# A change to a kernel

A Trainium2 kernel in raw Bass. Each change is traced through the code before it is run; then its result is given, and at the end why.

## The inputs

From the reference program:

~~~python
D_MODEL = 1024
BATCH = 1
SEQ = 256
DEPTH = 2
HEAD_DIM = 64
GROUP_W = D_MODEL // 4
MIX_W = 4 * GROUP_W
DIFF_HEADS = GROUP_W // HEAD_DIM
DIFF_QK_DIM = HEAD_DIM // 2
CONV_W = GROUP_W
CONV_KERNEL = 31
GMLP_HEADS = GROUP_W // HEAD_DIM
GMLP_W = GROUP_W
CHUNK = 128
FOX_HEADS = GROUP_W // HEAD_DIM
FOX_W = GROUP_W
D_FF = ((8 * D_MODEL // 3 + 127) // 128) * 128
Q_BLOCK = 128
N_MOD = 9
EPS = 1e-6
NEG_INF = -1e30
DIFF_Q0 = 0
DIFF_K0 = DIFF_Q0 + DIFF_HEADS * 2 * DIFF_QK_DIM
DIFF_V0 = DIFF_K0 + DIFF_HEADS * 2 * DIFF_QK_DIM
CONV0 = DIFF_V0 + DIFF_HEADS * HEAD_DIM
GMLP0 = CONV0 + 2 * CONV_W
FOX_Q0 = GMLP0 + 2 * GMLP_W
FOX_K0 = FOX_Q0 + FOX_W
FOX_V0 = FOX_K0 + FOX_W
FOX_F0 = FOX_V0 + FOX_W
IN_COLS = FOX_F0 + FOX_HEADS
DIL_GROUPS = ((128, 1), (512, 4), (2048, 16))
HEADS_PER_DIL_GROUP = 4
N_HEADS_A = HEADS_PER_DIL_GROUP * len(DIL_GROUPS)
N_HEADS_B = 6
N_HEADS_C = 6
N_HEADS = N_HEADS_A + N_HEADS_B + N_HEADS_C
MIX_WIDTH = N_HEADS * HEAD_DIM
def setup_inputs(seed=0):
    out = dict(first_inputs(seed))
    for name, value in second_inputs(seed + 1).items():
        if name != "x":
            out[name + "_2"] = value
    return out
def setup_inputs(seed=0):
    import zlib
    import numpy as np
    out = dict(_drawn_inputs(seed))
    spreads = {}
    factors = {'diff_qk_g': 7.763,
     'diff_out_g': 5.028,
     'conv_b': 7.022,
     'conv_norm_g': 5.49,
     'conv_norm_b': 8.0,
     'gmlp_norm_g': 8.0,
     'gmlp_norm_b': 8.0,
     'gmlp_bs': 3.074,
     'fox_qk_g': 8.0}
    for name, (base, spread) in spreads.items():
        noise = np.random.default_rng([zlib.crc32(name.encode()), seed]).standard_normal(out[name].shape)
        drawn = base * np.exp(spread * noise) if base else spread * noise
        out[name] = jnp.asarray(drawn.astype(out[name].dtype))
    for name, factor in factors.items():
        out[name] = (out[name] * factor).astype(out[name].dtype)
    return out
~~~

## The kernel

This version passes the check below. Parts that the changes do not touch are left out, as marked.

~~~python
from contextlib import ExitStack
import math
import numpy as np
import concourse.bass as bass
from concourse import mybir
F32 = mybir.dt.float32
F32R = mybir.dt.float32r
ALU = mybir.AluOpType
ACT = mybir.ActivationFunctionType
AX = mybir.AxisListType
P = 128
D = 1024
S = 256
L = 2
KT = D // P
# ... lines 16 to 24 left out
RING = 4
SCW = 384
# ... lines 27 to 40 left out
    at, parts = {}, []
    def put(name, a):
        at[name] = sum(p.shape[1] for p in parts)
# ... lines 44 to 63 left out
        for half in (0, 8):
# ... lines 65 to 77 left out
    before = (k < q).astype(np.float32)
    before = np.concatenate([before[:P, :], before[P:, P:]], axis=1)
# ... lines 80 to 96 left out
class Engine:
# ... lines 98 to 113 left out
    def step(self, mark=None, sem=None, by=1):
        s = sem or self.own
        self.count[s.name] = self.count.get(s.name, 0) + by
        if mark:
            self.plan.marks[self.part, mark] = (s.name, self.part, self.count[s.name])
        return by
# ... lines 120 to 124 left out
        return sum(self.old.totals.get((name, q), 0) for q in PARTS[:PARTS.index(part)]) + n
    def at(self, mark=None):
        if mark is None:
            return self._value(self.own.name, self.part, self.count.get(self.own.name, 0))
        if not self.old.marks:
            return 1
        for part in PARTS[PARTS.index(self.part)::-1]:
            if (part, mark) in self.old.marks:
                return self._value(*self.old.marks[part, mark])
        raise KeyError(mark)
# ... lines 135 to 139 left out
    def freed(self, phase, i, before=False):
        return self._chunks(phase, (START[phase] + i) // RING + (1 if before else 2),
                            CHUNKS["one"] // RING, CHUNKS["two"] // RING)
    def arrived(self, phase, i):
        n = START[phase] + i
        y = 2 if phase in TWO else 0
        loads = n // RING + 1 + (y if phase in TWO and n >= START["y"] else 0)
        return 16 * self._chunks(phase, loads, CHUNKS["one"] // RING, CHUNKS["two"] // RING + y)
# ... lines 148 to 152 left out
for _phases in (ONE, TWO):
    _at = 0
    for _name, _n in _phases.items():
        START[_name] = _at
        _at += _n
FF_PARTS = ((0, 6), (6, 6), (12, 5), (17, 5))
# ... lines 159 to 165 stand in the diff
        _at += (ONE if _part == "one" else TWO)[_name]
    SPLIT_CHUNKS[_part] = _at
    assert _at % 2 == 0
ADA_AT = {("f1in", p): 3 + p for p in range(1, 9)}
ADA_AT.update({("f1out", g): 12 + g for g in range(4)})
ADA_AT.update({("f2in", p): 15 + p for p in range(1, 7)})
# ... lines 172 to 180 left out
Z_UNITS = (("ca", (0, 1), 768, False), ("cg", (2, 3), 1024, False), ("dq", (4,), 0, False), ("dk", (5,), 256, False),
# ... lines 182 to 191 left out
Z2_BETWEEN = between_heads()
def slot_of(phase, i):
    return (START[phase] + i) % RING
def split_slot(phase, i):
    return (SPLIT_START[phase] + i) % 2
def k_tiles(phase, i):
    if phase in ("f1out", "f2out"):
# ... lines 199 to 204 left out
def halves(phase, i):
    n = k_tiles(phase, i)[1]
    return (0, (n + 1) // 2), ((n + 1) // 2, n // 2)
# ... lines 208 to 211 left out
        self.name, self.kind, self.maps, self.out_tile, self.half = name, kind, maps, out_tile, half
HEADS_ONE = [Head(f"d{h}", "diff", [(4 * (h // 2) + 2 * (h % 2) + c, h // 2, h // 2, "causal") for c in range(2)],
                  h // 2, h % 2) for h in range(4)]
HEADS_ONE += [Head(f"x{h}", "fox", [(h, h // 2, h // 2, "causal")], h // 2, h % 2) for h in range(4)]
HEADS_TWO = [Head(f"a{j}", "soft", [(4 * g + j, (4 * g + j) // 2, (4 * g + j) // 2, f"window{g}") for g in range(3)],
                  j // 2, j % 2) for j in range(4)]
# ... lines 218 to 221 left out
ARENA = 20480 + 2 * 6 * SCW
def lag(heads, j):
    return 1 if len(heads[j].maps) == 3 else 2
STEPS_AFTER = 3
SLOTS = 6
# ... lines 227 to 229 left out
    last = {}
# ... lines 231 to 233 left out
        if kind in banks:
            kind, i = "bank", banks[kind][i]
        before = last.get((kind, i))
        last[kind, i] = frees
        return i, before
    for u, h in enumerate(heads):
        h.u, h.pair = u, u // 2
# ... lines 241 to 258 left out
def build(nc, dram, out, at, old):
    plan = Plan()
    with ExitStack() as ctx:
# ... lines 262 to 265 left out
        bank = ctx.enter_context(nc.psum_tensor("bank", [P, 8, 512], F32))
        ring = sb("ring", RING, 8, 256)
        w_hi, w_lo = sb("w_hi", 2, 8, 256, dtype=F32R), sb("w_lo", 2, 8, 256, dtype=F32R)
        h = sb("h", KT, S)
        hn, hn_lo = sb("hn", KT, S, dtype=F32R), sb("hn_lo", KT, S, dtype=F32R)
# ... lines 271 to 283 left out
        def rounded(name, start, *dims):
            assert start + int(np.prod(dims)) <= ARENA
            return nc.alloc_sbuf_tensor_at(name, [P, *dims], dtype=F32R, offset=arena_at + 4 * start)
        def view(start, *dims):
            n = int(np.prod(dims))
            assert start + n <= ARENA
            v = arena[:, start:start + n]
            names = " ".join(f"d{i}" for i in range(len(dims)))
            if len(dims) == 1:
                return v
            return v.rearrange(f"p ({names}) -> p {names}", **{f"d{i}": d for i, d in enumerate(dims[1:], 1)})
        act_tmp = view(ARENA - 1024, 2, 512)
# ... lines 296 to 305 left out
        tile1, turned1 = view(0, SLOTS, SCW), view(SLOTS * SCW, SLOTS, SCW)
# ... lines 307 to 315 left out
        qd, kd, vd, qf, kf, vf, mix, fa, fb, yp, cv, u_, vg, ft, od, cg, cd, qs, rr = place.values()
        rows = view(8192, L, P)
        rows_cw = view(8192 + 256, L, P)
        rows_ws = view(8192 + 512, L, 4, P)
        rows_n2 = view(8192 + 1536, P)
        rows_c = view(8192 + 1664, P)
        q2 = view(0, 24, S)
# ... lines 323 to 330 stand in the diff
        result, result_rows = view(0, KT, S), view(KT * S, 2, D)
        def tab(name, n=P, off=0):
            return const[:, at[name] + off:at[name] + off + n]
        ident, ones = tab("ident"), tab("ones")
        norm_total, norm_rstd = bank[:, 4, 0:S], bank[:, 4, S:2 * S]
        normed = bank[:, 5:7, 0:S]
        eps = tab("eps", 1)
        tensor_done, scalar_done = sem("tensor_done"), sem("scalar_done")
        vector_done, pool_done = sem("vector_done"), sem("pool_done")
        weights_used = sem("weights_used")
# ... lines 341 to 343 left out
        weights_free = [sem(f"weights_free_{i}") for i in range(RING)]
        weights_in = [sem(f"weights_in_{i}") for i in range(RING)]
# ... lines 346 to 362 left out
        def _(sp):
# ... lines 364 to 461 left out
            for layer in eng.layers("one"):
                ffn("f1", dram["ffn1_w_in"], dram["ffn1_w_out"], layer)
                for _, chunks, col, _ in Z_UNITS:
                    for j, i in enumerate(chunks):
                        nk = 8 // len(chunks)
# ... lines 467 to 470 left out
            for layer in eng.layers("two"):
                for _, chunks, col, _ in Z2_UNITS:
                    for j, i in enumerate(chunks):
                        nk = 8 // len(chunks)
# ... lines 475 to 482 left out
                for i in range(16):
                    k0, nk = DN_PARTS[i % 4]
# ... lines 485 to 491 left out
        def _(pool):
            eng = Engine(pool, pool_done, plan, old)
            def split(phase, i):
                r, q = slot_of(phase, i), split_slot(phase, i)
                for half, done in enumerate((weights_split, weights_free[r])):
                    k0, n = halves(phase, i)[half]
                    ks = slice(half * 4, half * 4 + n)
                    pool.wait_ge(weights_rounded, eng.split_chunk(phase, i) * 2 + half + 1)
# ... lines 500 to 510 stand in the diff
        @block.tensor
        def _(pe):
            eng = Engine(pe, tensor_done, plan, old)
            mm = pe.matmul
            for slot in weights_free:
                pe.sem_inc(slot, 1)
            pe.sem_inc(weights_used, eng.step(None, weights_used, 4))
            def turn(dst, src, mark=None):
                n = src.shape[0]
                i = pe.transpose(dst, src, ident[0:n, 0:n])
                if mark:
                    i.then_inc(tensor_done, eng.step(mark))
            def terms(out, w, w_lo, x, x_lo, token_major, start, stop):
                for i, (a, b) in enumerate(((w, x), (w, x_lo), (w_lo, x))):
                    if token_major:
                        a, b = b, a
                    last = mm(out, a, b, start=start and i == 0, stop=stop and i == 2)
                return last
            def half_ready(phase, i, half):
                if half == 0:
                    pe.wait_ge(weights_split, eng.split_chunk(phase, i) + 1)
                else:
                    pe.wait_ge(weights_free[slot_of(phase, i)], eng.freed(phase, i))
            def product(phase, chunks, outs, token_major=False, free=(), first=None, part=(0, 1)):
# ... lines 535 to 539 left out
                for i in chunks:
                    q = split_slot(phase, i)
                    for half, (k0, n) in enumerate(halves(phase, i)):
# ... lines 543 to 545 left out
                        steps = [(c, k) for k in range(n) for c in range(2)] if first \
                            else [(c, k) for c in range(2) for k in range(n)]
                        for c, k in steps:
                            ws, xs = cols(c)
                            kx, kw = k_tiles(phase, i)[0] + k0 + k, half * 4 + k
# ... lines 551 to 556 left out
            def out_product(phase, chunks, x, outs, done, free, last_x):
                total = sum(k_tiles(phase, i)[1] for i in chunks)
                for i in chunks:
# ... lines 560 to 562 left out
                    for half, (k0, n) in enumerate(halves(phase, i)):
                        half_ready(phase, i, half)
                        for c in range(2):
                            if i == chunks[0] and half == 0:
                                for by, mark in free[c:c + 1]:
                                    pe.wait_ge(by, eng.at(mark))
                            ws = slice(c * P, (c + 1) * P)
                            for k in range(n):
                                kx, kw = k_tiles(phase, i)[0] + k0 + k, half * 4 + k
                                last = terms(outs[c], w_hi[:, q, kw, ws], w_lo[:, q, kw, ws], x[:, kx, 0], x[:, kx, 1],
                                             False, kx == 0, kx == total - 1)
                            if c == 1:
                                last.then_inc(weights_used, eng.step(f"used {phase} {i}" if half else
# ... lines 576 to 598 stand in the diff
                pe.wait_ge(vector_done, eng.at(f"h {n}"))
                mm(norm_total, ones, square[:], start=False, stop=True) \
                    .then_inc(tensor_done, eng.step(f"sum {n}"))
            def ada_reduce(layer, c):
# ... lines 603 to 720 left out
            def attention(heads, q_of, tile, tt, filler):
                for i in range(len(heads) + STEPS_AFTER):
                    if i < len(heads):
                        scores(heads[i], *q_of(heads[i])[:2])
                    filler(i, 0)
                    if i < len(heads) and len(heads[i].maps) == 3:
                        scores(heads[i], *q_of(heads[i])[:2], maps=(2,))
                    filler(i, 1)
                    for j, hd in enumerate(heads):
                        if j + lag(heads, j) == i:
                            turned(hd, *q_of(hd)[:2], tile)
                    for j, hd in enumerate(heads):
                        if j + lag(heads, j) + 1 == i:
                            outputs(hd, q_of(hd)[2], tt,
                                    f"heads {heads[0].name} {hd.pair - 2}" if hd.pair >= 2 else None)
            for layer in eng.layers("one"):
# ... lines 737 to 787 left out
                def between(i, rest):
# ... lines 789 to 792 left out
                    if i == 5:
# ... lines 794 to 796 left out
                        last.then_inc(tensor_done, eng.step("conv mean"))
                    if i == 6:
                        pe.wait_ge(scalar_done, eng.at("conv squares"))
                        for j in range(2):
                            last = mm(bank[:, 1, 0:S], ones, cg[:, j, :], start=(j == 0), stop=(j == 1))
                        last.then_inc(tensor_done, eng.step("conv var"))
                    if i == 8:
                        pe.wait_ge(vector_done, eng.at("conv centred"))
# ... lines 805 to 817 stand in the diff
                norm_sum("z2")
                def freed_by(p):
                    i = Z2_UNITS[p][0]
                    return (vector_done, f"by cos {i}") if i in ROTARY else (scalar_done, f"z2 out {i}")
                def z2_unit(p, part=(0, 1)):
                    _, chunks, _, tm = Z2_UNITS[p]
                    b = (bank[:, p % 4] if p < BEFORE_HEADS else bank[:, p % 2]).rearrange("p (c s) -> p c s", c=2)
                    before = p - (4 if p <= BEFORE_HEADS else 2)
                    product("z2", chunks, (b[:, 0], b[:, 1]), token_major=tm, part=part,
                            free=(freed_by(before),) if before >= 0 and 0 in part else (),
# ... lines 828 to 839 left out
                pe.wait_ge(scalar_done, eng.at("z2 out 14"))
                pe.wait_ge(vector_done, eng.at("unseen in parts"))
                def filler(i, rest):
                    for p, half in Z2_BETWEEN[i][1:] if rest else Z2_BETWEEN[i][:1]:
                        z2_unit(p, (half,))
                    if not rest:
                        return
                    for unit, step in ((15, 5), (16, 9), (5, 11), (11, 11), (17, 13)):
# ... lines 848 to 877 stand in the diff
                    product("up", (i,), (b[:, 0], b[:, 1]), first=None if i else "up",
                            free=((parts_done, f"up split {i - 4}"),) if i >= 4 else ())
                for g in range(4):
                    out_product("dn", tuple(range(4 * g, 4 * g + 4)), up2,
                                (bank[:, 2 * (g % 2), 0:S], bank[:, 2 * (g % 2) + 1, 0:S]), f"dn out {g}",
                                ((vector_done, f"dn squares {2 * g - 4}"), (vector_done, f"dn squares {2 * g - 3}"))
# ... lines 884 to 886 left out
            for t in range(2):
                for k in range(KT):
                    pe.wait_ge(vector_done, eng.at(f"normed k final {k}"))
# ... lines 890 to 894 left out
        def _(act):
# ... lines 896 to 913 left out
            def round_half(phase, i, half):
                r, q = slot_of(phase, i), split_slot(phase, i)
                k0, n = halves(phase, i)[half]
                act.wait_ge(weights_used, eng.split_chunk(phase, i) * 2 + half + 1)
                f(w_hi[:, q, half * 4:half * 4 + n], ring[:, r, k0:k0 + n], ACT.Copy).then_inc(weights_rounded, 1)
            def round_chunk(phase, i):
                act.wait_ge(weights_in[slot_of(phase, i)], eng.arrived(phase, i))
                for half in range(2):
                    round_half(phase, i, half)
# ... lines 923 to 1003 left out
            def copies(hd, tile, tt):
                if hd.kind == "stick":
# ... lines 1006 to 1008 left out
                    f(tt[:, hd.ps[0][0]], bank[:, hd.sb[0][0], 0:SCW], ACT.Exp) \
                        .then_inc(scalar_done, eng.step(f"copied {hd.name} 0"))
                    return
                for m in range(len(hd.pb)):
                    act.wait_ge(tensor_done, eng.at(f"turned {hd.name} {m}"))
                    if hd.ps[m][1]:
# ... lines 1015 to 1021 stand in the diff
                    between(i)
                    for j, hd in enumerate(heads):
# ... lines 1024 to 1029 stand in the diff
            norm_root("f1")
            copy_row(1)
            round_chunk("f1in", 0)
            copy_row(3)
            for layer in eng.layers("one"):
# ... lines 1035 to 1075 left out
                act.wait_ge(weights_used, eng.at("used z 10"))
# ... lines 1077 to 1079 left out
                act.wait_ge(weights_used, eng.at("used z 11"))
                f(vg[:], bank[:, 1].rearrange("p (c s) -> p c s", c=2), ACT.Gelu_apprx_tanh) \
                    .then_inc(scalar_done, eng.step("gate gelu"))
                functions(ln_exp)
                act.wait_ge(vector_done, eng.at("gate stats"))
                f(small[:, 20:22], small[:, 16:20].rearrange("p (c b) -> p c b", c=2)[:, :, 1], ACT.Ln, bias=eps) \
                    .then_inc(scalar_done, eng.step())
# ... lines 1087 to 1093 stand in the diff
                    if i == 6:
                        act.wait_ge(tensor_done, eng.at("conv var"))
                        f(rstd[:], bank[:, 1, 0:S], ACT.Ln, bias=eps, scale=1.0 / 256) \
                            .then_inc(scalar_done, eng.step())
                        act.wait_ge(scalar_done, eng.at())
                        f(rstd[:], rstd[:], ACT.Exp, scale=-0.5).then_inc(scalar_done, eng.step("conv rstd"))
                    if i == 7:
                        act.wait_ge(vector_done, eng.at("heads d0 1"))
                        f(qs[:, 0], od[:].rearrange("p a s -> p (a s)"), ACT.Square) \
                            .then_inc(scalar_done, eng.step("od squares"))
                    if i == 8:
                        group_rstd("od", 0, 0, 64)
                        functions("silu_and_others")
                        act.wait_ge(vector_done, eng.at("conv normed"))
                        for j in range(2):
                            f(mix[:, 2 + j, :], cd[:, j, :], ACT.Silu,
# ... lines 1110 to 1116 stand in the diff
                ffn("f2")
            for layer in eng.layers("two"):
                ahead[0] = 0
                round_to("z2", 1)
                norm("z2")
                def copy_out(p):
                    i, chunks, _, _ = Z2_UNITS[p]
                    act.wait_ge(weights_used, eng.at(f"used z2 {chunks[-1]}"))
# ... lines 1125 to 1136 left out
                    if i == 11:
                        dst = k2[:, 10:12, :]
                    elif i < 18:
                        dst = v2[:, :, 256 * (i - 12):256 * (i - 11)]
                    else:
                        dst = gates[:, 2 * (i - 18):2 * (i - 17), :]
                    f(dst, b, ACT.Copy).then_inc(scalar_done, eng.step(f"z2 out {i}"))
                for p in range(BEFORE_HEADS):
                    round_to("z2", Z2_UNITS[p][1][-1] + 1)
                    copy_out(p)
                round_to("z2", BEFORE_HEADS + 3)
                def between(i):
# ... lines 1149 to 1166 stand in the diff
                for i in range(16):
                    act.wait_ge(weights_used, eng.at(f"used up {i}"))
                    if i >= 2:
                        act.wait_ge(vector_done, eng.at(f"up squared {i - 2}"))
                    f(act_tmp[:, i % 2], bank[:, i % 4], ACT.Relu).then_inc(relu_done, eng.step(f"up relu {i}", relu_done))
# ... lines 1172 to 1175 left out
                    act.wait_ge(vector_done, eng.at(f"up squared {i}"))
                    f(up2[:, 2 * i:2 * i + 2, 0, :], bank[:, i % 4].rearrange("p (c s) -> p c s", c=2), ACT.Copy) \
                        .then_inc(relu_done, eng.step(f"up hi {i}", relu_done))
# ... lines 1179 to 1189 left out
        def _(dve):
            eng = Engine(dve, vector_done, plan, old)
            tt, ts, stt = dve.tensor_tensor, dve.tensor_scalar, dve.scalar_tensor_tensor
# ... lines 1193 to 1362 left out
                            .then_inc(vector_done, eng.step(f"scaled {hd.name}" if m == n - 1 and j else None))
            def pair_out(heads, i, dst):
                hd = heads[i]
                if hd.half == 0:
# ... lines 1367 to 1375 stand in the diff
                    if j:
                        dve.wait_ge(vector_done, eng.at())
                    for i in range(2):
# ... lines 1379 to 1385 left out
                        ins.then_inc(vector_done, eng.step("conv out" if j == CONV_K - 1 and i else None))
                tap[0] += n
            def attention(heads, tile, dst, filler):
                for i in range(len(heads) + STEPS_AFTER):
                    three = i < len(heads) and len(heads[i].maps) == 3
                    if i < len(heads):
                        maxima(heads[i], tile, (0, 1) if three else (0, 1, 2))
                    for j, hd in enumerate(heads):
                        if j + 1 == i:
                            scaling(hd, tile)
                    if three:
                        maxima(heads[i], tile, (2,))
                    for j in range(len(heads)):
                        if j + lag(heads, j) + 1 == i:
                            pair_out(heads, j, dst)
                    filler(i)
            for layer in eng.layers("one"):
# ... lines 1403 to 1495 left out
                for k, op in ((0, ALU.mult), (1, ALU.add)):
                    i = tt(vg[:], vg[:], gain[:, k:k + 1].to_broadcast([P, 2, 256]), op)
                    i.then_inc(vector_done, eng.step("gate normed" if k else None))
                    if not k:
                        dve.wait_ge(vector_done, eng.at())
                for j in range(4):
                    dve.wait_ge(tensor_done, eng.at(f"mixed {j // 2}"))
                    r = slice(64 * (j % 2), 64 * (j % 2) + 64)
                    dst = mix[r, 4 + j // 2, :].rearrange("p (c t) -> p c t", c=2)
                    b = bank[:, j // 2].rearrange("p (a c s) -> p a c s", a=2, c=2)[r, j % 2]
                    bias = par[r, O_BS + (j // 2) * P:O_BS + (j // 2 + 1) * P].rearrange("p (o t) -> p o t", o=1)
                    tt(dst, b, bias.to_broadcast([64, 2, P]), ALU.add).then_inc(vector_done, eng.step())
# ... lines 1508 to 1514 stand in the diff
                            stt(cd[:, j, :], bank[:, 0, 0:S], -1.0 / 256, cv[:, j, :], ALU.mult, ALU.add) \
                                .then_inc(vector_done, eng.step("conv centred" if j else None))
                    if i == 7:
                        dve.wait_ge(scalar_done, eng.at("conv rstd"))
                        for j in range(2):
                            tt(cd[:, j, :], cd[:, j, :], rstd[:], ALU.mult) \
                                .then_inc(vector_done, eng.step("conv normed" if j else None))
                    if i == 9:
                        dve.wait_ge(scalar_done, eng.at("od rstd"))
# ... lines 1524 to 1531 stand in the diff
                        k = 2 * i + c
                        add_last_square("seven f2" if k == KT - 1 else None)
# ... lines 1534 to 1540 stand in the diff
                dve.wait_ge(vector_done, eng.at())
                scale_norm("f2", lambda k: col(der, 16 + k), 48)
                ffn("f2", 64, layer)
            for layer in eng.layers("two"):
                if layer == 0:
                    for dst, src in ((ident_r, "ident"), (unseen, "before_neg")):
                        dve.tensor_copy(dst[:], tab(src)).then_inc(vector_done, eng.step("unseen in parts"))
# ... lines 1548 to 1554 left out
                for n, i in enumerate(ROTARY):
# ... lines 1556 to 1564 left out
                    if i < 6:
                        dst = q2[:, 4 * i:4 * i + 4, :].rearrange("p (t a) s -> p t a s", a=2)
# ... lines 1567 to 1571 left out
                        for m in range(2):
                            ts(dst[:, 0:t, m], rot[:, 0:t], tab("in64_eighth", 1, m), None, ALU.mult) \
                                .then_inc(vector_done, eng.step(f"rotated {i}" if m else None))
                    else:
                        k0 = 2 * (i - 6)
                        if half:
                            dve.tensor_copy(k2[:, k0 + 1, :], src[:, 1]).then_inc(vector_done, eng.step(f"by cos {i}"))
# ... lines 1579 to 1601 stand in the diff
                        add_last_square("seven up" if k == KT - 1 else None)
# ... lines 1603 to 1610 stand in the diff
                scale_norm("up", lambda k: col(norm2, 16 + 8 * layer + k))
                for i in range(16):
                    dve.wait_ge(relu_done, eng.at(f"up relu {i}"))
                    tt(bank[:, i % 4], act_tmp[:, i % 2], bank[:, i % 4], ALU.mult) \
                        .then_inc(vector_done, eng.step(f"up squared {i}"))
                    dve.wait_ge(relu_done, eng.at(f"up hi {i}"))
                    two = slice(2 * i, 2 * i + 2)
                    tt(up2[:, two, 1, :], bank[:, i % 4].rearrange("p (c s) -> p c s", c=2), up2[:, two, 0, :],
                       ALU.subtract).then_inc(parts_done, eng.step(f"up split {i}", parts_done))
# ... lines 1620 to 1639 left out
    table, at = constant_tables()
# ... lines 1641 to 1648 left out
    _, counted = program(Plan())
    nc, _ = program(counted)
    r = run_bass_kernel_spmd(nc, [{f"in_{n}": a for n, a in arrays.items()}], core_ids=[0])
    return r.results[0]["out_0"]
~~~

## The check

Each version is built for the chip and then run in the instruction-level simulator with its race detector on. The run must end, and the outputs must be finite and agree with the reference within bounds. A version can fail by a data race, a semaphore race, a deadlock, NaN or inf, wrong values, a read of memory that it has not written, or a refusal by the build. The simulator fills memory that was never written with NaN and refuses most reads of bytes that still belong to an earlier tile.

## Change 1, to the kernel above

~~~diff
--- before.py
+++ after.py
@@ -159,7 +159,8 @@
 DN_PARTS = ((0, 8), (8, 8), (16, 8), (24, 8))
 assert sum(n for _, n in FF_PARTS) == FT
 SPLIT_START, SPLIT_CHUNKS = {}, {}
-for _part, _phases in (("one", ("f1in", "f1out", "z", "f2in", "f2out")), ("two", ("z2", "up", "dn"))):
+for _part, _phases in (("one", ("f1in", "f1out", "z", "o", "f2in", "f2out")),
+                       ("two", ("z2", "y", "wo", "up", "dn"))):
     _at = 0
     for _name in _phases:
         SPLIT_START[_name] = _at
@@ -323,8 +324,7 @@
         k2 = view(6144, 12, S)
         v2 = view(9216, 2, MIXW2)
         gates = view(12288, 24, S)
-        o2 = view(18432, KT, S)
-        merged = view(9216, KT, S)
+        o2, o2_lo = rounded("o2", 18432, KT, S), rounded("o2_lo", 0, KT, S)
         up2 = rounded("up2", 0, 32, 2, S)
         tile2, turned2 = view(20480, SLOTS, SCW), view(20480 + SLOTS * SCW, SLOTS, SCW)
         raw, by_cos = view(20480, 2, 2 * S), view(20480 + 4 * S, 2, S)
@@ -500,11 +500,11 @@
                     pool.tensor_tensor(w_lo[:, q, ks], ring[:, r, k0:k0 + n], w_hi[:, q, ks], ALU.subtract) \
                         .then_inc(done, 1)
             for layer in eng.layers("one"):
-                for phase in ("f1in", "f1out", "z", "f2in", "f2out"):
+                for phase in ("f1in", "f1out", "z", "o", "f2in", "f2out"):
                     for i in range(ONE[phase]):
                         split(phase, i)
             for layer in eng.layers("two"):
-                for phase in ("z2", "up", "dn"):
+                for phase in ("z2", "y", "wo", "up", "dn"):
                     for i in range(TWO[phase]):
                         split(phase, i)
             eng._close()
@@ -576,23 +576,25 @@
                                                                      f"half used {phase} {i}", weights_used))
                             elif half and i == chunks[-1]:
                                 last.then_inc(tensor_done, eng.step(done))
-            def plain_product(phase, chunks, x, outs, done, parts=((0, KT),), free=()):
-                total = sum(n for _, n in parts)
-                for i, (k0, nk) in zip(chunks, parts):
-                    s = slot_of(phase, i)
-                    for c in range(2):
-                        if i == chunks[0]:
+            def output(phase, i, outs, done, free=(), ready=None):
+                q = split_slot(phase, i)
+                for half, (k0, n) in enumerate(halves(phase, i)):
+                    half_ready(phase, i, half)
+                    steps = [(c, k) for k in range(n) for c in range(2)] if ready \
+                        else [(c, k) for c in range(2) for k in range(n)]
+                    for c, k in steps:
+                        kx, ws = k0 + k, slice(c * P, (c + 1) * P)
+                        if kx == 0:
                             for by, mark in free[c:c + 1]:
                                 pe.wait_ge(by, eng.at(mark))
-                        if c == 0:
-                            pe.wait_ge(weights_in[s], eng.arrived(phase, i))
-                        for k in range(nk):
-                            last = mm(outs[c], ring[:, s, k, c * P:(c + 1) * P], x[:, k0 + k, :],
-                                      start=(k0 + k == 0), stop=(k0 + k == total - 1))
-                        if c == 1:
-                            last.then_inc(weights_free[s], 1)
-                        elif i == chunks[-1]:
+                        if ready and c == 0:
+                            ready(kx)
+                        last = terms(outs[c], w_hi[:, q, half * 4 + k, ws], w_lo[:, q, half * 4 + k, ws], hn[:, kx],
+                                     hn_lo[:, kx], False, kx == 0, kx == KT - 1)
+                        if kx == KT - 1 and c == 0:
                             last.then_inc(tensor_done, eng.step(done))
+                    last.then_inc(weights_used, eng.step(f"used {phase} {i}" if half else
+                                                         f"half used {phase} {i}", weights_used))
             def norm_sum(n):
                 pe.wait_ge(vector_done, eng.at(f"seven {n}"))
                 mm(norm_total, ones, square_sum[:], start=True, stop=False)
@@ -805,13 +807,14 @@
                         group_sum("od", "group64", 0)
                 attention(HEADS_ONE, lambda hd: (qd, kd, vd) if hd.kind == "diff" else (qf, kf, vf),
                           tile1, turned1, between)
-                pe.wait_ge(vector_done, eng.at("heads d0 3"))
-                pe.wait_ge(vector_done, eng.at("od normed"))
-                pe.wait_ge(scalar_done, eng.at("conv done"))
+                def mix_ready(k):
+                    mark = {0: "mix parts 0", 2: "mix parts 1", 4: "mix parts 2", 6: "heads d0 2", 7: "heads d0 3"}.get(k)
+                    if mark:
+                        pe.wait_ge(vector_done, eng.at(mark))
                 for i in range(4):
-                    plain_product("o", (i,), mix, (bank[:, 2 * (i % 2), 0:S], bank[:, 2 * (i % 2) + 1, 0:S]), f"o {i}",
-                                  free=((vector_done, f"h o {2 * i - 4}"), (vector_done, f"h o {2 * i - 3}"))
-                                  if i >= 2 else ())
+                    output("o", i, (bank[:, 2 * (i % 2), 0:S], bank[:, 2 * (i % 2) + 1, 0:S]), f"o {i}",
+                           free=((vector_done, f"h o {2 * i - 4}"), (vector_done, f"h o {2 * i - 3}")) if i >= 2 else (),
+                           ready=mix_ready if i == 0 else None)
                 norm_sum("f2")
                 ffn("f2", layer)
             for layer in eng.layers("two"):
@@ -848,30 +851,34 @@
                         if step == i:
                             pe.wait_ge(scalar_done, eng.at(f"z2 out {unit}"))
                 attention(HEADS_TWO, lambda hd: (q2, k2, v2), tile2, turned2, filler)
-                y_parts = (("a", 0, 2), ("b", 2, 3), ("c", 5, 3))
-                for i in range(4):
-                    s = slot_of("y", i)
-                    pe.wait_ge(weights_in[s], eng.arrived("y", i))
+                def y_product(i):
+                    q = split_slot("y", i)
                     if i == 0:
                         pe.wait_ge(scalar_done, eng.at("z2 out 29"))
                     if i >= 2:
-                        pe.wait_ge(vector_done, eng.at(f"merged {i - 2}"))
-                    for br, (_, k0, nk) in enumerate(y_parts):
-                        if i == 0:
-                            pe.wait_ge(vector_done, eng.at(f"heads a0 {(1, 4, 7)[br]}"))
-                        b = bank[:, 3 * (i % 2) + br].rearrange("p (c s) -> p c s", c=2)
+                        pe.wait_ge(vector_done, eng.at(f"merged parts {i - 2}"))
+                    for half, (k0, n) in enumerate(halves("y", i)):
+                        half_ready("y", i, half)
                         for c in range(2):
-                            for k in range(nk):
-                                last = mm(b[:, c], ring[:, s, k0 + k, c * P:(c + 1) * P], o2[:, k0 + k, :],
-                                          start=(k == 0), stop=(k == nk - 1))
-                        if br == 1:
-                            last.then_inc(tensor_done, eng.step(f"y {i}"))
-                    last.then_inc(weights_free[s], 1)
-                pe.wait_ge(vector_done, eng.at("merged 3"))
+                            for k in range(k0, k0 + n):
+                                br = 0 if k < 2 else 1 if k < 5 else 2
+                                if i == c == 0 and k in (0, 2, 5):
+                                    pe.wait_ge(vector_done, eng.at(f"heads a0 {(1, 4, 7)[br]}"))
+                                ws = slice(c * P, (c + 1) * P)
+                                b = bank[:, 3 * (i % 2) + br].rearrange("p (c s) -> p c s", c=2)
+                                last = terms(b[:, c], w_hi[:, q, k, ws], w_lo[:, q, k, ws], o2[:, k], o2_lo[:, k],
+                                             False, k in (0, 2, 5) and c == 0, k in (1, 4, 7) and c == 1)
+                        last.then_inc(weights_used, eng.step(f"used y {i}" if half else f"half used y {i}", weights_used))
+                def merged_ready(k):
+                    if k % 2 == 0:
+                        pe.wait_ge(vector_done, eng.at(f"merged parts {k // 2}"))
                 for i in range(4):
-                    plain_product("wo", (i,), merged, (bank[:, 2 * (i % 2), 0:S], bank[:, 2 * (i % 2) + 1, 0:S]),
-                                  f"wo {i}", free=((vector_done, f"h wo {2 * i - 4}"),
-                                                   (vector_done, f"h wo {2 * i - 3}")) if i >= 2 else ())
+                    y_product(i)
+                for i in range(4):
+                    b = 0 if i % 2 else 6
+                    output("wo", i, (bank[:, b, 0:S], bank[:, b + 1, 0:S]), f"wo {i}",
+                           free=((vector_done, f"h wo {2 * i - 4}"), (vector_done, f"h wo {2 * i - 3}")) if i >= 2 else (),
+                           ready=merged_ready if i == 0 else None)
                 norm_sum("up")
                 for i in range(16):
                     b = bank[:, i % 4].rearrange("p (c s) -> p c s", c=2)
@@ -1015,7 +1022,16 @@
                         act.wait_ge(tensor_done, eng.at(hd.ps[m][1]))
                     f(tt[:, hd.ps[m][0]], bank[:, hd.pb[m][0], 0:SCW], ACT.Copy) \
                         .then_inc(scalar_done, eng.step(f"copied {hd.name} {m}"))
-            def attention(heads, tile, tt, between, after):
+            def pair_high(heads, i, dst):
+                hd = heads[i]
+                if hd.half == 0 or hd.kind == "diff":
+                    return
+                act.wait_ge(tensor_done, eng.at(f"out {hd.name}"))
+                b = bank[:, 6 + hd.pair % 2].rearrange("p (a s) -> p a s", a=2)
+                for a in range(2):
+                    f(dst(hd)[64 * a:64 * a + 64], b[64 * a:64 * a + 64, a], ACT.Copy) \
+                        .then_inc(scalar_done, eng.step(f"high {heads[0].name} {hd.pair}" if a else None))
+            def attention(heads, tile, tt, dst, between, after):
                 for i in range(len(heads) + STEPS_AFTER):
                     if i < len(heads):
                         exps(heads[i], tile)
@@ -1024,6 +1040,9 @@
                         if j + lag(heads, j) == i:
                             copies(hd, tile, tt)
                     after(i)
+                    for j in range(len(heads)):
+                        if j + lag(heads, j) + 1 == i:
+                            pair_high(heads, j, dst)
             def copy_row(c):
                 act.wait_ge(tensor_done, eng.at(f"first ada row {c}"))
                 f(ada_row[:, c // 2], bank[0:1, 1, :], ACT.Copy).then_inc(scalar_done, eng.step(f"ada row {c}"))
@@ -1087,7 +1106,17 @@
                 act.wait_ge(scalar_done, eng.at())
                 f(small[:, 20:22], small[:, 20:22], ACT.Exp, scale=-0.5) \
                     .then_inc(scalar_done, eng.step("gate rstd"))
+                def mix_high(t, mark):
+                    act.wait_ge(vector_done if mark != "conv done" else scalar_done, eng.at(mark))
+                    f(hn[:, 2 * t:2 * t + 2], mix[:, 2 * t:2 * t + 2], ACT.Copy) \
+                        .then_inc(scalar_done, eng.step(f"mix high {t}"))
                 def between(i):
+                    if i == 0:
+                        mix_high(2, "mixed out")
+                    if i in (2, 3):
+                        round_chunk("o", i - 2)
+                    if i == 9:
+                        mix_high(0, "od normed")
                     if i == 5:
                         act.wait_ge(vector_done, eng.at("conv centred"))
                         f(cg[:], cd[:], ACT.Square).then_inc(scalar_done, eng.step("conv squares"))
@@ -1110,7 +1139,10 @@
                               bias=par[:, R_CONV_NB + j:R_CONV_NB + j + 1],
                               scale=par[:, R_CONV_G + j:R_CONV_G + j + 1]) \
                                 .then_inc(scalar_done, eng.step("conv done" if j else None))
-                attention(HEADS_ONE, tile1, turned1, lambda i: None, between)
+                        mix_high(1, "conv done")
+                attention(HEADS_ONE, tile1, turned1, lambda hd: hn[:, 6 + hd.out_tile], lambda i: None, between)
+                for i in range(2, 4):
+                    round_chunk("o", i)
                 ahead[0] = 0
                 round_to("f2in", 1)
                 norm("f2", 48)
@@ -1149,18 +1181,38 @@
                     for p, half in Z2_BETWEEN[i + 1] if i + 1 < len(Z2_BETWEEN) else ():
                         if half == 0:
                             round_to("z2", p + 2)
+                    if i + 1 == len(Z2_BETWEEN) - 1:
+                        round_chunk("y", 0)
                 def after(i):
                     for p, half in Z2_BETWEEN[i]:
                         if half == 1:
                             copy_out(p)
-                attention(HEADS_TWO, tile2, turned2, between, after)
+                attention(HEADS_TWO, tile2, turned2, lambda hd: o2[:, hd.out_tile], between, after)
                 functions("sigmoid_and_others")
-                for i in range(4):
-                    if i == 2:
-                        act.wait_ge(scalar_done, eng.at("z2 out 29"))
+                def open_gates(i):
                     for br in range(3):
                         g = gates[:, 8 * br + 2 * i:8 * br + 2 * i + 2, :]
                         f(g, g, ACT.Sigmoid).then_inc(scalar_done, eng.step(f"gate {i}" if br == 2 else None))
+                def merged_high(i):
+                    act.wait_ge(vector_done, eng.at(f"merged {i}"))
+                    f(hn[:, 2 * i:2 * i + 2], bank[:, 3 * (i % 2)].rearrange("p (c s) -> p c s", c=2), ACT.Copy) \
+                        .then_inc(scalar_done, eng.step(f"merged high {i}"))
+                round_chunk("y", 1)
+                act.wait_ge(scalar_done, eng.at("z2 out 29"))
+                open_gates(0)
+                open_gates(1)
+                round_chunk("y", 2)
+                open_gates(2)
+                open_gates(3)
+                round_chunk("y", 3)
+                merged_high(0)
+                round_chunk("wo", 0)
+                merged_high(1)
+                round_chunk("wo", 1)
+                merged_high(2)
+                merged_high(3)
+                round_chunk("wo", 2)
+                round_chunk("wo", 3)
                 ahead[0] = 0
                 round_to("up", 1)
                 norm("up")
@@ -1367,9 +1419,16 @@
                     return
                 dve.wait_ge(tensor_done, eng.at(f"out {hd.name}"))
                 b = bank[:, 6 + hd.pair % 2].rearrange("p (a s) -> p a s", a=2)
+                if hd.kind != "diff":
+                    dve.wait_ge(scalar_done, eng.at(f"high {heads[0].name} {hd.pair}"))
                 for a in range(2):
-                    dve.tensor_copy(dst(hd)[64 * a:64 * a + 64], b[64 * a:64 * a + 64, a]) \
-                        .then_inc(vector_done, eng.step(f"heads {heads[0].name} {hd.pair}" if a else None))
+                    r = slice(64 * a, 64 * a + 64)
+                    if hd.kind == "diff":
+                        i = dve.tensor_copy(dst(hd)[r], b[r, a])
+                    else:
+                        high, low = dst(hd)
+                        i = tt(low[r], b[r, a], high[r], ALU.subtract)
+                    i.then_inc(vector_done, eng.step(f"heads {heads[0].name} {hd.pair}" if a else None))
             tap = [0]
             def conv_taps(n):
                 for j in range(tap[0], min(tap[0] + n, CONV_K)):
@@ -1508,7 +1567,13 @@
                     dve.wait_ge(vector_done, eng.at())
                     tt(dst, dst, u_[r, j // 2, :].rearrange("p (c t) -> p c t", c=2), ALU.mult) \
                         .then_inc(vector_done, eng.step("mixed out" if j == 3 else None))
+                def mix_low(t):
+                    dve.wait_ge(scalar_done, eng.at(f"mix high {t}"))
+                    two = slice(2 * t, 2 * t + 2)
+                    tt(hn_lo[:, two], mix[:, two], hn[:, two], ALU.subtract).then_inc(vector_done, eng.step(f"mix parts {t}"))
                 def between(i):
+                    if i == 1:
+                        mix_low(2)
                     if i == 5:
                         dve.wait_ge(tensor_done, eng.at("conv mean"))
                         for j in range(2):
@@ -1524,8 +1589,11 @@
                         for j in range(2):
                             stt(mix[:, j, :], od[:, j, :], col(der, 38), rr[:, 0, j * S:(j + 1) * S],
                                 ALU.mult, ALU.mult).then_inc(vector_done, eng.step("od normed" if j else None))
+                        mix_low(1)
+                        mix_low(0)
                 attention(HEADS_ONE, tile1,
-                          lambda hd: od[:, hd.out_tile, :] if hd.kind == "diff" else mix[:, 6 + hd.out_tile, :],
+                          lambda hd: od[:, hd.out_tile, :] if hd.kind == "diff" else
+                          (hn[:, 6 + hd.out_tile], hn_lo[:, 6 + hd.out_tile]),
                           between)
                 for i in range(4):
                     for c in range(2):
@@ -1534,7 +1602,7 @@
                         if c == 0:
                             dve.wait_ge(tensor_done, eng.at(f"o {i}"))
                         else:
-                            dve.wait_ge(weights_free[slot_of("o", i)], eng.freed("o", i))
+                            dve.wait_ge(weights_used, eng.at(f"used o {i}"))
                         stt(h[:, k, :], bank[:, 2 * (i % 2) + c, 0:S], col(mod, 40 + k), h[:, k, :],
                             ALU.mult, ALU.add).then_inc(vector_done, eng.step(f"h o {k}"))
                         take_square(h[:, k, :], "h f2" if k == KT - 1 else None)
@@ -1579,23 +1647,23 @@
                         tt(k2[:, k0:k0 + t, :], rot[:, 0:t], by_cos[:, 0:t], ALU.add) \
                             .then_inc(vector_done, eng.step(f"rotated {i}"))
                     dve.wait_ge(vector_done, eng.at())
-                attention(HEADS_TWO, tile2, lambda hd: o2[:, hd.out_tile, :], lambda i: None)
+                attention(HEADS_TWO, tile2, lambda hd: (o2[:, hd.out_tile], o2_lo[:, hd.out_tile]), lambda i: None)
                 for i in range(4):
-                    dve.wait_ge(tensor_done, eng.at(f"y {i}"))
+                    branches = [bank[:, 3 * (i % 2) + br].rearrange("p (c s) -> p c s", c=2) for br in range(3)]
+                    gate = [gates[:, 8 * br + 2 * i:8 * br + 2 * i + 2, :] for br in range(3)]
+                    total = branches[0]
                     dve.wait_ge(scalar_done, eng.at(f"gate {i}"))
-                    dst = merged[:, 2 * i:2 * i + 2, :]
-                    t = act_tmp[:, 0].rearrange("p (c s) -> p c s", c=2)
-                    for br in range(3):
-                        if br == 2:
-                            dve.wait_ge(weights_free[slot_of("y", i)], eng.freed("y", i))
-                        b = bank[:, 3 * (i % 2) + br].rearrange("p (c s) -> p c s", c=2)
-                        g = gates[:, 8 * br + 2 * i:8 * br + 2 * i + 2, :]
-                        tt(t if br else dst, b, g, ALU.mult).then_inc(vector_done, eng.step())
+                    dve.wait_ge(weights_used, eng.at(f"half used y {i}"))
+                    tt(total, total, gate[0], ALU.mult).then_inc(vector_done, eng.step())
+                    dve.wait_ge(weights_used, eng.at(f"used y {i}"))
+                    for br in (1, 2):
+                        t = act_tmp[:, br - 1].rearrange("p (c s) -> p c s", c=2)
+                        tt(t, branches[br], gate[br], ALU.mult).then_inc(vector_done, eng.step())
                         dve.wait_ge(vector_done, eng.at())
-                        if br:
-                            tt(dst, dst, t, ALU.add) \
-                                .then_inc(vector_done, eng.step(f"merged {i}" if br == 2 else None))
-                            dve.wait_ge(vector_done, eng.at())
+                        tt(total, total, t, ALU.add).then_inc(vector_done, eng.step(f"merged {i}" if br == 2 else None))
+                    dve.wait_ge(scalar_done, eng.at(f"merged high {i}"))
+                    two = slice(2 * i, 2 * i + 2)
+                    tt(hn_lo[:, two], total, hn[:, two], ALU.subtract).then_inc(vector_done, eng.step(f"merged parts {i}"))
                 for i in range(4):
                     for c in range(2):
                         k = 2 * i + c
@@ -1603,8 +1671,8 @@
                         if c == 0:
                             dve.wait_ge(tensor_done, eng.at(f"wo {i}"))
                         else:
-                            dve.wait_ge(weights_free[slot_of("wo", i)], eng.freed("wo", i))
-                        tt(h[:, k, :], bank[:, 2 * (i % 2) + c, 0:S], h[:, k, :], ALU.add) \
+                            dve.wait_ge(weights_used, eng.at(f"used wo {i}"))
+                        tt(h[:, k, :], bank[:, (0 if i % 2 else 6) + c, 0:S], h[:, k, :], ALU.add) \
                             .then_inc(vector_done, eng.step(f"h wo {k}"))
                         take_square(h[:, k, :], "h up" if k == KT - 1 else None)
                 dve.wait_ge(vector_done, eng.at())
~~~

### Trace

1. Hunks in diff order.
 - SPLIT tables: "o" joins part one; "y" and "wo" join part two.
 - Arena views: `o2` becomes F32R at 18432, `o2_lo` is F32R at 0, and `merged` goes.
 - Pool splits the new phases.
 - PE: `plain_product` becomes `output` (three-term, halves, `weights_used`). The o call gets `mix_ready`. `y_product` uses banks 0-5; wo uses banks 6,7 and 0,1.
 - ACT: `pair_high`, `mix_high`, `merged_high`, `open_gates`, and rounding of o, y and wo.
 - DVE: `pair_out` writes low parts; `mix_low` is new; merging is done in PSUM with both `act_tmp` slots; the h loops wait on `weights_used`.

2. Split counting. Each new phase has 4 chunks, so `assert _at % 2 == 0` keeps its parity. PE starts `weights_used` at 4. ACT waits for `split_chunk*2 + half + 1`: chunk 0 needs 1 and 2, chunk 1 needs 3 and 4, chunk 2 half 0 needs 5. That 5 is the first half-use increment by PE. `output` and `y_product` each increment once per half, on the last c=1 matmul, so the sequence has no gap. The old PE increment of `weights_free[s]` is gone and Pool's half-1 `done` gives exactly one, so `freed` is unchanged and there is no double increment.

3. `output`. With 8 tiles, halves are (0,4),(4,4). `kx == 0` starts each c, and the two c outputs lie in different banks. `kx == KT-1 and c == 0` raises `o i`; the later c=1 instruction raises `used o i`. In the ready form c=1 is still last. DVE reads the c=0 bank after the first mark and the c=1 bank after the second, so no bank is shared with a running matmul.

4. `y_product` start flags. Does starting only at c=0 lose anything? In the bank of branch 0, c=0 k=0 starts and clears the bits of the whole 2 KiB bank. c=0 k=1 adds. c=1 k=0 has no start, finds its columns clear and overwrites. This is the Trainium skill's PSUM rule for groups sharing a bank on disjoint columns. Branch 1: k=2 starts with c=0 in half 0, and k=4 in half 1 adds for both c. Branch 2: k=5 starts after k=4, in its own bank. `last_mm` changes nothing in the sums. The sums are right.

5. Early use of branch 0. DVE waits for `half used y i` and multiplies bank 3*(i%2) in place. Half 1 of PE has k=4..7, banks +1 and +2 only. Branches 1 and 2 are read after `used y i`. ACT reads `total` after `merged i`; DVE reads it again after `merged high i`. PE reuses these banks for y i+2 only after `merged parts i`. No collision. Each DVE instruction has one PSUM input, the other being gate, t or hn in SBUF.

6. DVE read-after-write in merging. The product into t slot 0 is followed by `wait_ge(vector_done, eng.at())` before the add, which also covers the total product. The product into t slot 1 then sits beside the first add, in other bytes, and the next wait covers both. `act_tmp` occupies 24064..25088, over the tail of `turned2` (22784..25088). Its first write follows `used y 0`, and PE's y 0 follows every output matmul in order. Closed.

7. `o2_lo` over q2. Is a query tile overwritten while needed? `o2_lo` is 0..2048, q2 tiles 0-7. Pair 0 writes tile 0 after a1's output; q tile 0 is a0's map g=0, already scored. Pair 1 writes tile 1, which is a1's. Later pairs come after all of a0-a3, whose tiles are 0-11. Out tiles for the later heads are left out, but `(1, 4, 7)[br]` with k starts 0, 2, 5 fits pair = tile. `up2` at 0 is written only after `used up 0`, which is behind y on PE. `o2` at 18432..20480 ends exactly where `tile2` begins, and gates end at 18432.

8. hn as a destination in part one. `mix_high(2)` writes hn[4:6] after `mixed out`. That needs the gate normalisation, hence the last z chunk (11), and the later PE mixing, so the visible z readers are finished. Tiles 6,7 get the fox pairs at marks `heads d0 2` and `3`. `mix_ready` covers k=0-1, 2-3, 4-5, 6 and 7. The next norm writes hn after `used o 3`, awaited by DVE.

9. o 0 starts after `mix parts 0`, sooner than before. It writes banks 0,1. Their visible late uses are conv mean, conv var and the od sum; od's is consumed before `od normed`, which precedes `mix parts 0`. Banks 2,3 come at o 1, after `heads d0 3`. The score-bank table is left out, but in part two the z2 fillers occupy `p % 2`, which fits banks 0,1 lying outside it there.

10. Cycles in part one. DVE step 8 waits for `high d0 2`, which ACT raises after its step-8 callback. That callback needs `conv normed` (DVE step 7) and the PE od sum (visible wait `conv centred`), neither behind DVE step 8. Step 9: ACT waits for `od normed`; DVE raises it before `mix_low(1)` and `mix_low(0)`, and pair_out(x2) returns at half 0. Step 10 handles x3. Rounding of o 0 and o 1 at steps 2 and 3 needs z 10 and z 11 used, both already past. o 2 and o 3 need o 0 and o 1, with nothing on ACT behind them.

11. Cycles in part two heads. DVE pair_out at step i waits for ACT's end of step i. ACT step i needs maxima(i) and scaling(i-1), both before pair_out in DVE's step, and PE output(i), which needs copies of step i-1. No loop. PE overwrites bank 6+pair%2 only after `heads a0 pair-2`, raised after both the ACT and DVE reads.

12. Rounding after the heads. y 0 is rounded at the last-but-one step; it needs z2's second last chunk used. `Z2_BETWEEN` is left out; `after` indexes it at every i, so it has at least 19 entries and the call comes no earlier than step 17, when scores have ended. y 2 needs y 0 used, which needs `heads a0 7` and `z2 out 29`. y 3 needs y 1. wo 0 needs y 2, which needs `merged parts 0`, after `merged_high(0)`. wo 1 needs y 3, needing `merged parts 1`, after `merged_high(1)`. wo 2 needs wo 0 used, which needs `merged parts 3`, and `merged_high(3)` precedes it. Every edge points backward.

13. wo banks. wo 0 uses 6,7, free since `heads a0 7`. wo 1 uses 0,1, behind wo 0's wait for `merged parts 3`. wo 2 and wo 3 wait for h wo 0/1 and 2/3. DVE reads `(0 if i % 2 else 6) + c`, matching PE. The norm's bank 4 is free after `merged parts 3`.

14. Operand dtypes: w_hi, w_lo, hn, hn_lo, o2 and o2_lo are all F32R. The high part is an ACT Copy into F32R; the low part is a subtraction, Pool's for w_lo and DVE's for the others, paired as in `terms`. PSUM writes are fp32.

15. Weighing. No fault was found. The riskiest accesses are `o2_lo` over q2 tiles 0-7, closed by `tensor_done` `out` preceding each write, and the rounding of y 0 inside the heads, whose schedule table is left out. The forecast is a pass, with a hidden-schedule deadlock as the main remaining doubt.

Verdict before the run: it passes the check (chance of passing: 83 in 100).

### Result

The version passed the check. It also gave the right result on a Trainium2 chip.

## Why change 1 passed

A near version failed with a data race:

~~~text
PsumBankConflict: PSUM bank conflict (core 0): DVE READ(bank) and the earlier PE WRITE(bank) both use PSUM bank 0, partitions 0-31, and nothing orders them: the earlier instruction is PE instruction #9982 and engine DVE is only synchronized with PE instructions through #9967.
Prior Instruction I-13436 :  PE Matmult out=[dt.float32@bank_set:[[4096, 128], [1, 256]]] in=[dt.float32r@hn_set+768:[[2048, 128], [1, 256]], dt.float32r@w_lo_set+2816:[[4096, 128], [1, 128]]] start_tensor_calc=False stop_tensor_calc=False tile_size=(128, 128) tile_position=(0, 0) 
[cut]
~~~

From that version to this one:

~~~diff
--- before.py
+++ after.py
@@ -1673,5 +1673,5 @@
                         else:
                             dve.wait_ge(weights_used, eng.at(f"used wo {i}"))
-                        tt(h[:, k, :], bank[:, 2 * (i % 2) + c, 0:S], h[:, k, :], ALU.add) \
+                        tt(h[:, k, :], bank[:, (0 if i % 2 else 6) + c, 0:S], h[:, k, :], ALU.add) \
                             .then_inc(vector_done, eng.step(f"h wo {k}"))
                         take_square(h[:, k, :], "h up" if k == KT - 1 else None)
~~~

The bank choice for `wo` stands in two engines' code and must agree. The tensor side sets `b = 0 if i % 2 else 6`: chunk 0 lands in banks 6 and 7, chunk 1 in 0 and 1. The vector side reads `bank[:, (0 if i % 2 else 6) + c, 0:S]` after `wo {i}` or `used wo {i}`, so each wait covers the bank it reads.

The near version read `2 * (i % 2) + c`. At chunk 0, c = 0 it read bank 0, ordered only behind `wo 0`, while the tensor engine was already filling bank 0 for chunk 1. The message's operands agree: 2816 = 2048 + 3·256 is `w_lo` slot 1, tile 3, c = 0, and `hn_set+768` is tile 3, the third term of `terms`. From #9967 to #9982 are 15 instructions: three matmuls finish chunk 0's c = 1, and twelve cover tiles 0 to 3 of chunk 1. That fits if waits are not numbered. The DVE read's chunk is inferred, since the message does not give it.

The deciding rule comes from the message, which names the bank and partitions 0-31. The Trainium skill's PSUM page agrees: two engines in one bank and quadrant at once is an error. Even without overlap in time, that read would take another product's values (not run).

The trace in hindsight. The forecast was right. Step 13 decided it: "DVE reads `(0 if i % 2 else 6) + c`, matching PE", the exact line the near version had wrong. Step 15 ranked `o2_lo` over the queries and the rounding of y 0 as riskier; the near run shows the bank match was a sharp risk too."}

Steps 8 and 10 rested on chunk 11 being the last of z, and step 7 on out tiles of later heads; those lines are left out. Step 9 guessed the score banks, and step 12 inferred the length of `Z2_BETWEEN`. The pass settles the deadlock doubt and, in the simulator, the early start of o 0; the chip run gave the right result.

To carry over. When a change moves a product to other PSUM banks, work out the bank for each chunk on the writing and the reading engine, and check that each reader's wait covers the last matmul that wrote that bank, directly or through another engine's wait.
